# A change to a kernel

A Trainium2 kernel in raw Bass. Each change is traced through the code before it is run; then its result is given, and at the end why.

## The inputs

From the reference program:

~~~python
D_MODEL = 2048
BATCH = 1
SEQ = 256
DEPTH = 2
CHUNK = 64
QBLOCK = 128
N_A_LAYERS = DEPTH // 2
N_B_LAYERS = DEPTH - N_A_LAYERS
EXPAND = 2
W_A = EXPAND * D_MODEL
POOL_WINDOWS = (2, 4, 8, 16)
N_POOL_GROUPS = len(POOL_WINDOWS)
G_A = W_A // N_POOL_GROUPS
N_HEADS = 16
QK_NOPE = 128
QK_ROPE = 64
QK_HEAD = QK_NOPE + QK_ROPE
V_HEAD = 128
KV_LORA = 512
Q_LORA = 512
W_B = N_HEADS * V_HEAD
ROPE_THETA = 10000.0
EPS = 1e-6
DEPTH_2 = 1
HEAD_DIM = 64
A_HEADS = 16
A_KV_HEADS = 2
WINDOW = 128
BLOCK = 128
B_HEADS = 16
KV_RANK = 256
IDX_HEADS = 16
IDX_DIM = 64
TOPK_MAX = 256
NUM_BUCKETS = 32
MAX_DISTANCE = 128
D_FF = 5632
CONV_WIDTH = 3
NEG_INF = -1e30
IDX_SCALE = IDX_DIM ** -0.5 * IDX_HEADS ** -0.5
MIX_WIDTH = (A_HEADS + B_HEADS) * HEAD_DIM
A_Q = A_HEADS * HEAD_DIM
A_KV = A_KV_HEADS * HEAD_DIM
B_Q = B_HEADS * HEAD_DIM
I_Q = IDX_HEADS * IDX_DIM
IN_WIDTH = A_Q + 2 * A_KV + B_Q + KV_RANK + I_Q + IDX_DIM + IDX_HEADS
_drawn_inputs = setup_inputs
def setup_inputs(seed=0):
    out = dict(first_inputs(seed))
    for name, value in second_inputs(seed + 1).items():
        if name != "x":
            out[name + "_2"] = value
    return out
def setup_inputs(seed=0):
    import zlib
    import numpy as np
    out = dict(_drawn_inputs(seed))
    spreads = {}
    factors = {'a_norm_g': 3.294,
     'a_scale': 4.562,
     'kv_norm_g': 8.0,
     'kv_latent_g': 8.0,
     'k_norm_g': 8.0,
     'b_norm_g': 8.0,
     'b_q_latent_g': 8.0,
     'b_q_norm_g': 8.0,
     'norm_attn_2': 17.196,
     'attn_sinks_2': 64.0,
     'kv_norm_2': 64.0,
     'norm_ffn_2': 33.792,
     'conv_b_2': 62.104,
     'norm_final_2': 7.812,
     'b_mod_2': 3.54,
     'rel_bias_2': 8.0}
    for name, (base, spread) in spreads.items():
        noise = np.random.default_rng([zlib.crc32(name.encode()), seed]).standard_normal(out[name].shape)
        drawn = base * np.exp(spread * noise) if base else spread * noise
        out[name] = __import__('jax').numpy.asarray(drawn.astype(out[name].dtype))
    for name, factor in factors.items():
        out[name] = (out[name] * factor).astype(out[name].dtype)
    return out
~~~

## The kernel

This version passes the check below. Parts that the changes do not touch are left out, as marked.

~~~python
from contextlib import ExitStack
import numpy as np
import concourse.bass as bass
from concourse import mybir
F32 = mybir.dt.float32
F32R = mybir.dt.float32r
I32 = mybir.dt.int32
ALU = mybir.AluOpType
ACT = mybir.ActivationFunctionType
AX = mybir.AxisListType
P = 128
TOK = 256
HALVES = TOK // P
D = 2048
KD = D // P
EPS = 1e-6
NEG = -1e30
POOL_WINDOWS = (2, 4, 8, 16)
GROUPS = len(POOL_WINDOWS)
# ... lines 20 to 22 left out
HEADS = 16
NOPE, ROPE, VD, LORA = 128, 64, 128, 512
QK = NOPE + ROPE
CHUNK = 64
PAIRS = HEADS // 2
HD = 64
TILES = HEADS * HD // P
RANK = 256
# ... lines 31 to 36 stand in the diff
IDX_SCALE = HD ** -0.5 * HEADS ** -0.5
COL_QA, COL_KA, COL_VA, COL_QB, COL_C, COL_QI, COL_KW = 0, 1024, 1152, 1280, 2304, 2560, 3584
# ... lines 39 to 42 left out
RING = 4
AHEAD = 3
SLAB_K = 2
SLAB_N = 512
SLAB = SLAB_K * SLAB_N
SC = P + TOK
V_A_NORM, V_A_SCALE, V_KV_NORM, V_KV_LAT, V_B_NORM, V_Q_LAT = 0, 16, 48, 64, 68, 84
# ... lines 50 to 52 left out
TWO_PI_A = 6.28125
TWO_PI_B = float(np.float32(np.round((2 * np.pi - TWO_PI_A) * 2 ** 21) / 2 ** 21))
TWO_PI_C = float(2 * np.pi - TWO_PI_A - TWO_PI_B)
ROUND = 1.5 * 2 ** 23
PI_CLAMP = 3.1415925
def constants():
    q = np.arange(P)[:, None]
    parts = {}
    parts["ident"] = np.eye(P)
    parts["dup0"] = (np.arange(P)[:, None] == np.arange(P)[None] % HD)
    parts["dup1"] = (np.arange(P)[:, None] == HD + np.arange(P)[None] % HD)
    k0, k1 = np.arange(P)[None], np.arange(TOK)[None]
# ... lines 65 to 71 stand in the diff
    parts["rwindow"] = np.tile(np.array([1 / w for w in POOL_WINDOWS])[None], (P, 1))
    parts["inv_freq"] = np.tile(np.float32(10000.0) ** (-np.arange(0, ROPE, 2, dtype=np.float32) / np.float32(ROPE)), 4)[:, None]
# ... lines 74 to 76 left out
    exact = BUCKETS // 2
    large = exact + (np.log(np.maximum(n, 1).astype(np.float32) / exact) / np.log(128 / exact) * (BUCKETS - exact)).astype(np.int32)
# ... lines 79 to 85 stand in the diff
        at += a.shape[1]
    return np.ascontiguousarray(np.concatenate([a.astype(np.float32) for a in parts.values()], 1)), cols
SB_END = 229344
LOW, MOD_AT, W_AT, MID, H_AT, FAR = 16512, 73824, 82048, 114816, 148288, 181056
# ... lines 90 to 100 stand in the diff
        due = max(due, x + min(y - x, (n - a) * (y - x) // (b - a))) if n >= a else due
    return due
def ff_at(i):
    return FF_AT + (16 + 24 * (i - 1) if i else 0)
class Count:
    def __init__(self):
        self.k = 0
    def step(self, n=1):
        self.k += n
    def value(self, add=0):
        return self.k + add
    def total(self):
        return self.k
    def slot(self, ring):
        return self.k % ring
    def turn(self, ring, add=0):
        return self.k // ring + add
def two_block_kernel(nc, t, out, cols):
    fixed = ExitStack()
    with fixed:
# ... lines 121 to 128 left out
        def sem(name):
            return fixed.enter_context(nc.semaphore(name))
        low = home(LOW, MOD_AT)
# ... lines 132 to 138 stand in the diff
        rms_std = low("rms_std", [P, TOK])
        rms_inv = low("rms_inv", [P, TOK])
        mod = low("mod", [P, 6, KD])
# ... lines 142 to 148 stand in the diff
        sinks = low("sinks", [P, HEADS])
        x_sq = low("x_sq", [P, HALVES, 4])
# ... lines 151 to 153 left out
        mod_acc = home(MOD_AT, W_AT)("mod_acc", [P, D])
# ... lines 155 to 158 left out
        h_hi = h_sb("h_hi", [P, KD, TOK], F32R)
        h_lo = h_sb("h_lo", [P, KD, TOK], F32R)
        mod_sb = home(MOD_RAW_AT, SB_END)
        mod_raw = [mod_sb(f"mod_raw{s}", [P, 1024]) for s in range(MOD_RING)]
        def tab(name, a=0, b=None, rows=P):
            lo, hi = cols[name]
            return table[0:rows, lo + a:(hi if b is None else lo + b)]
        acc = [fixed.enter_context(nc.psum_tensor(f"acc{s}", [P, 4, TOK], F32)) for s in range(2)]
        sums = fixed.enter_context(nc.psum_tensor("sums", [P, 2, 512], F32))
        side = fixed.enter_context(nc.psum_tensor("side", [P, 2, 512], F32))
        rms_sum, lat_sum = sums[:, 0, 0:TOK], sums[:, 1, 0:TOK]
        acc_banks = [a[:, :, :].rearrange("p (b j) t -> p b (j t)", b=2) for a in acc]
        bias_lines = nc.dram_tensor("bias_lines", [2 * HEADS, P, SC], F32)
        pos = home(MOD_RAW_AT - 1024, MOD_RAW_AT)("pos", [P, TOK], I32)
        mid = home(MID, H_AT)
        x_tok = mid("x_tok", [P, HALVES, D])
        rows = [mid(f"vec_rows{s}", [P, P]) for s in range(4)]
        mid, far = home(MID, H_AT), home(FAR, MOD_RAW_AT - 1024)
        pool_hi = far("pool_hi", [P, 8, TOK], F32R)
        pool_lo = far("pool_lo", [P, 8, TOK], F32R)
        y_hi = far("y_hi", [P, 8, TOK], F32R)
        y_lo = far("y_lo", [P, 8, TOK], F32R)
# ... lines 181 to 186 stand in the diff
        gate_b = mid("gate_b", [P, HEADS, TOK])
        kq = [mid(f"kq{s}", [P, 4, TOK]) for s in range(2)]
# ... lines 189 to 193 left out
        mid = far = home(FAR, FAR + 16384)
# ... lines 195 to 206 left out
        kr_rot = far("kr_rot", [P, TOK])
# ... lines 208 to 214 stand in the diff
        q_hi = far("q_hi", [P, 4, TOK], F32R)
        q_lo = far("q_lo", [P, 4, TOK], F32R)
        m_kinv = far("m_kinv", [P, 2 * TOK])
        mid = home(MID, H_AT)
# ... lines 219 to 223 left out
        bias = far("bias", [P, HEADS, TOK])
# ... lines 225 to 243 left out
        mid, far = home(MID, H_AT), home(FAR, SB_END)
# ... lines 245 to 256 left out
        ident_in, table_in, vec_in, rel_in, pos_in, bias_in, bias_out, sinks_in = map(sem, (
            "ident_in", "table_in", "vec_in", "rel_in", "pos_in", "bias_in", "bias_out", "sinks_in"))
        rope_rows_in = sem("rope_rows_in")
        x_in = [sem(f"x_in{m}") for m in range(4)]
        const_set, x_turned, vec_turned, vec_ready, line_sum, line_ready = map(sem, (
            "const_set", "x_turned", "vec_turned", "vec_ready", "line_sum", "line_ready"))
# ... lines 263 to 268 left out
        y_hi_ready, y_lo_ready = map(sem, ("y_hi_ready", "y_lo_ready"))
        csilu_ready, mod_summed, mod_ready = map(sem, ("csilu_ready", "mod_summed", "mod_ready"))
        mod_landed = [sem(f"mod_landed{s}") for s in range(MOD_RING)]
        lat_sq, lat_stat, lat_std, lat_norm, lat_hi_ready, lat_lo_ready = map(sem, (
            "lat_sq", "lat_stat", "lat_std", "lat_norm", "lat_hi_ready", "lat_lo_ready"))
        angle_ready, trig_ready, kr_ready, kr_done = map(sem, ("angle_ready", "trig_ready", "kr_ready", "kr_done"))
        m_ksq, m_sq, m_swapped, m_folded, gate_ready, m_stat, m_std, m_recip, m_diag_ready, m_spread, m_kinv_ready, m_qk, m_score, m_max_ready, m_exp, m_prob_ready, \
# ... lines 276 to 282 stand in the diff
            att.append({n: sem(f"{kind}_{n}") for n in (
                "score", "max", "exp", "inv", "prob", "turned", "turned_in", "pv", "mix_hi", "mix_lo")})
        conv_silu_ready, f_hi_ready, f_lo_ready = map(sem, ("conv_silu_ready", "f_hi_ready", "f_lo_ready"))
        fin_ready, fin_turned, fin_inv = map(sem, ("fin_ready", "fin_turned", "fin_inv"))
        y_copied = sem("y_copied")
        y_scaled = [sem(f"y_scaled{m}") for m in range(4)]
        y_stored = sem("y_stored")
        dve_step = sem("dve_step")
        mod_used = sem("mod_used")
# ... lines 292 to 298 left out
        def f32(ap):
            return ap.bitcast(F32)
# ... lines 301 to 303 left out
        def _(sp):
            slabs = Count()
            def load(src, k, n):
                sp.wait_ge(lo_ready, slabs.value(1))
                s = slabs.slot(RING)
# ... lines 309 to 314 stand in the diff
            ident_cols = slice(*cols["ident"])
            assert ident_cols.start == 0
            sp.dma_start(table[:, ident_cols], t["consts"][:, ident_cols]).then_inc(ident_in, 16)
# ... lines 318 to 323 left out
            def pool_out(g):
                for m in range(4):
                    stream(a_out, G_A, g * G_A, m * SLAB_N)
            def late_vectors():
# ... lines 328 to 332 left out
                sp.dma_start(rows[3][0:3 * KF - P, :], taps[P:3 * KF, :]).then_inc(vec_in, 16)
                sp.dma_start(rows[3][3 * KF - P:4 * KF - P, :], t["conv_b_2"][0].rearrange("(r c) -> r c", c=P)).then_inc(vec_in, 16)
            for g in range(GROUPS):
                for half in range(2):
                    for r in range(0, D, SLAB_K * P):
                        load(a_in[bass.ds(r, SLAB_K * P), bass.ds(g * G_A + half * SLAB_N, SLAB_N)], SLAB_K, SLAB_N)
# ... lines 339 to 351 stand in the diff
            stream(t["b_w_in"][0], D, 0, 0)
# ... lines 353 to 372 left out
            for w in (t["w_uk_2"], t["w_uv_2"]):
                for r in range(RANK // P):
                    sp.wait_ge(lo_ready, slabs.value(1))
                    s = slabs.slot(RING)
# ... lines 377 to 382 stand in the diff
                        stream(t["w_out_2"][0], D // 2, r * (D // 2), i * 1024 + m * SLAB_N)
# ... lines 384 to 402 left out
        def _(gp):
            for row, swapped, g in ((V_KR, V_KRS, t["k_norm_g"]), (V_QR, V_QRS, t["b_q_norm_g"][0])):
                for rep in range(2):
                    gp.dma_start(rows[0][row:row + 1, rep * ROPE:(rep + 1) * ROPE], g[NOPE:QK].unsqueeze(0)).then_inc(rope_rows_in, 16)
                    for half in range(2):
                        lo = rep * ROPE + half * (ROPE // 2)
# ... lines 409 to 415 stand in the diff
            w_mod = t["w_mod_2"][0]
            loads = Count()
            for v in range(6):
                for j in range(MOD_TILES):
# ... lines 420 to 425 left out
                    if loads.total() == MOD_HELD + MOD_RING:
                        for m in range(1, 4):
                            gp.wait_ge(sq_ready, m + 1)
# ... lines 429 to 438 stand in the diff
                    pr, inv = prob[p % AHEAD], a_inv[p % AHEAD]
                    for half, (lo, hi) in enumerate(((0, P), (P, SC))):
# ... lines 441 to 449 stand in the diff
            slabs, done, macros, groups, lats = (Count() for _ in range(5))
            def split(n):
                for _ in range(n):
                    s = slabs.slot(RING)
                    act.wait_ge(raw_landed[s], slabs.turn(RING, 1) * 16)
                    act.wait_ge(slab_used, slabs.value(1))
                    act.activation(w_hi[s][:, :], raw[s][:, :], ACT.Copy).then_inc(hi_ready, 1)
                    slabs.step()
# ... lines 458 to 497 left out
            def h_part(j, shift=None, hi=h_hi):
                norms.step()
                act.wait_ge(norm_ready, norms.value())
                x = tmp[j // 2 % 2][:, j % 2 * 2:j % 2 * 2 + 2, :]
                if shift is None:
                    last = act.activation(hi[:, 2 * j:2 * j + 2, :], x, ACT.Copy)
                else:
                    for n in range(2):
                        c = 2 * j + n
                        last = act.activation(hi[:, c, :], x[:, n, :], ACT.Identity, bias=mod[:, shift, c:c + 1])
                last.then_inc(h_hi_ready, 1)
            def h_split(shift=None):
                for j in range(KD // 2):
                    h_part(j, shift)
# ... lines 512 to 522 left out
            act.activation(x_ms[:, :], x_ms[:, :], ACT.Sqrt, bias=eps[:, :], scale=1.0 / D).then_inc(std_ready, 1)
# ... lines 524 to 530 stand in the diff
            def pooled_hi(q):
                pools.step()
                act.wait_ge(pool_ready, pools.value())
                act.activation(pool_hi[:, 4 * q:4 * q + 4, :], tmp[q][:, :, :], ACT.Copy).then_inc(pool_hi_ready, 1)
# ... lines 535 to 566 stand in the diff
                for j in (2 * m, 2 * m + 1):
                    h_part(j, hi=hk_hi)
# ... lines 569 to 608 left out
            for m in range(4):
                split(8 if m < 3 else 6)
                if m == 3:
                    split_queries(2)
# ... lines 613 to 628 stand in the diff
                macros.step()
                act.wait_ge(m_pv, pairs.value(1))
                act.activation(vs[slot][:, :, :], acc[s][:, 2:4, :], ACT.Copy)
                act.activation(tmp[0][:, 0:2, :], acc[s][:, 0:2, :], ACT.Square).then_inc(m_ksq, 1)
# ... lines 633 to 701 left out
            m_hi(PAIRS - 1)
# ... lines 703 to 721 stand in the diff
            for i in range(3):
                for m in range(2):
# ... lines 724 to 734 stand in the diff
            s = product(8)
            taken(act.activation(proj[:, 24:28, :], acc[s][:, :, :], ACT.Copy))
# ... lines 737 to 739 left out
            def attention(kind):
                sm = att[kind]
                for step in range(TILES + 3):
# ... lines 743 to 752 left out
                    if step < TILES:
                        pr, a = prob[step % AHEAD], step % AHEAD
                        act.wait_ge(sm["max"], step + 1)
                        for half, (lo, hi) in enumerate(((0, P), (P, SC))):
                            for e in range(2):
                                last = act.activation(pr[:, e, lo:hi], pr[:, e, lo:hi], ACT.Exp,
                                                      bias=a_neg[a][:, half, e:e + 1], accum_out=a_sum[a][:, half, e:e + 1])
                        if kind == 0:
# ... lines 761 to 768 stand in the diff
                    act.wait_ge(idx_added, p - AHEAD + 1)
                act.activation(prob[p % AHEAD][:, :, :], acc_banks[p % 2][:, :, 0:SC], ACT.Relu).then_inc(idx_relu, 1)
            for o in ([kb[:, 4 * n:4 * n + 4, :] for n in range(2)], [vb_tok[:, n, :] for n in range(2)]):
                done.step(2)
                act.wait_ge(slab_used, done.value(RING))
# ... lines 774 to 825 left out
        def _(dve):
# ... lines 827 to 832 left out
            def link(ins):
                steps.step()
                ins.then_inc(dve_step, 1)
                dve.wait_ge(dve_step, steps.value())
# ... lines 837 to 851 left out
            def split(n):
                for _ in range(n):
                    s = slabs.slot(RING)
                    dve.wait_ge(hi_ready, slabs.value(1))
                    dve.tensor_tensor(w_lo[s][:, :], raw[s][:, :], f32(w_hi[s][:, :]), ALU.subtract).then_inc(lo_ready, 1)
                    slabs.step()
                    mod_tiles()
# ... lines 859 to 874 left out
            def col(c, n=1, rows=P):
                return vec[0:rows, c:c + n]
# ... lines 877 to 894 left out
            def norm_parts(first, gain, shift=None, inv=rms_inv[:, :], hi=h_hi, lo=h_lo):
                def part(j):
                    return tmp[j // 2 % 2][:, j % 2 * 2:j % 2 * 2 + 2, :]
                def scaled(j):
                    if first + j >= 4:
                        dve.wait_ge(h_lo_ready, first + j - 3)
                    for n in range(2):
                        c = 2 * j + n
                        if inv is not None:
                            last = dve.scalar_tensor_tensor(part(j)[:, n, :], xT[:, c, :], gain(c), inv, ALU.mult, ALU.mult)
                        else:
                            last = dve.tensor_scalar(part(j)[:, n, :], xT[:, c, :], gain(c), None, ALU.mult)
                    last.then_inc(norm_ready, 1)
                def low(j):
                    dve.wait_ge(h_hi_ready, first + j + 1)
                    c = 2 * j
                    if shift is None:
                        last = dve.tensor_tensor(lo[:, c:c + 2, :], part(j), f32(hi[:, c:c + 2, :]), ALU.subtract)
                    else:
                        for n in range(2):
                            last = dve.scalar_tensor_tensor(lo[:, c + n, :], part(j)[:, n, :], mod[:, shift, c + n:c + n + 1],
                                                            f32(hi[:, c + n, :]), ALU.add, ALU.subtract)
                    last.then_inc(h_lo_ready, 1)
                return scaled, low
            def norm(first, gain, shift=None, inv=rms_inv[:, :]):
                scaled, low = norm_parts(first, gain, shift, inv)
                scaled(0)
                scaled(1)
                for j in range(KD // 2):
                    low(j)
                    if j + 2 < KD // 2:
                        scaled(j + 2)
            sq_adds, squares = Count(), Count()
            def add_squares(m):
# ... lines 929 to 932 left out
                dve.tensor_tensor(tmp[0][:, :, :], tmp[0][:, :, :], tmp[1][:, :, :], ALU.add).then_inc(sq_added, 1)
            dve.wait_ge(vec_turned, 1)
            dve.tensor_copy(vec[:, :], side[:, 0, 0:V_ROWS]).then_inc(vec_ready, 1)
# ... lines 936 to 943 stand in the diff
                if scale is None:
                    taken(dve.tensor_tensor(xT[:, bass.ds(m, 4), :], acc[s][:, :, :], xT[:, bass.ds(m, 4), :], ALU.add))
                else:
                    for n in range(4):
                        x = flat(xT[:, bass.ds(m + n, 1), :])
                        last = dve.scalar_tensor_tensor(x, acc[s][:, n, :], mod[:, scale, bass.ds(m + n, 1)], x, ALU.mult, ALU.add)
                    taken(last)
            mods = Count()
            def take_mod(v):
                mods.step()
                dve.wait_ge(mod_summed, mods.value())
                m = flat(mod[:, bass.ds(v, 1), :])
                dve.tensor_tensor(m, side[:, 1, 0:KD], vec[:, bass.ds(v * KD + V_BMOD, KD)], ALU.add).then_inc(mod_ready, 1)
# ... lines 957 to 959 left out
            def split_to(n):
                split(n - slabs.total())
# ... lines 962 to 976 left out
            def pooled_lo(q):
# ... lines 978 to 980 left out
                dve.tensor_tensor(pool_lo[:, c, :], tmp[q][:, :, :], f32(pool_hi[:, c, :]), ALU.subtract).then_inc(pool_lo_ready, 1)
            def gate(g, q):
                s = product(4)
                for n in range(4):
# ... lines 985 to 997 stand in the diff
                    dve.wait_ge(acc_taken[macros.slot(2)], macros.turn(2, 2))
# ... lines 999 to 1009 stand in the diff
                pool(g, 0)
                split_to(at + 16)
                pooled_lo(0)
                split_to(at + 20)
# ... lines 1014 to 1026 stand in the diff
            scaled, low = norm_parts(8, lambda c: col(V_KV_NORM + c), inv=None, hi=hk_hi, lo=hk_lo)
# ... lines 1028 to 1035 stand in the diff
                scaled(2 * m + 1)
                split(1)
# ... lines 1038 to 1069 left out
            latent(kq[0], 4, V_KV_LAT, c_hi, c_lo)
            split(6)
# ... lines 1072 to 1093 stand in the diff
                dve.wait_ge(kr_ready, 1)
                dve.scalar_tensor_tensor(kr_rot[:, :], kr_raw[:, :], col(V_KR), cos[:, :], ALU.mult, ALU.mult)
                link(dve.scalar_tensor_tensor(kr_swap[:, :], kr_swap[:, :], col(V_KRS), sin[:, :], ALU.mult, ALU.mult))
                dve.tensor_tensor(kr_rot[:, :], kr_rot[:, :], kr_swap[:, :], ALU.add).then_inc(kr_done, 1)
            dve.wait_ge(line_sum, 1)
            dve.tensor_copy(lines[:, :], side[0:2 * HEADS, 1, 0:SC]).then_inc(line_ready, 1)
            for m in range(4):
# ... lines 1101 to 1108 stand in the diff
                if m >= 2:
# ... lines 1110 to 1207 left out
            dve.wait_ge(mod_ready, 6)
            dve.scalar_tensor_tensor(gain2[:, :], mod[:, 4, :], 1.0, col(V_NORM_FFN, KD), ALU.add, ALU.mult)
            for i in range(3):
                split(16)
# ... lines 1212 to 1220 stand in the diff
            split(2)
            done.step(8 + 2)
            macros.step(2)
            dve.wait_ge(side_done, 2)
# ... lines 1225 to 1228 left out
            def attention(kind):
# ... lines 1230 to 1246 left out
                def reciprocals(p):
# ... lines 1248 to 1251 left out
                    dve.reciprocal(a_inv[a][:, :, :], a_sum[a][:, :, :]).then_inc(sm["inv"], 1)
                def mix_low(p):
# ... lines 1254 to 1260 stand in the diff
                    if 0 <= step - 1 < TILES:
# ... lines 1262 to 1265 left out
            dve.tensor_copy(idx[:, 0:P], tab("causal_mask", P, TOK))
            link(dve.tensor_copy(idx[:, P:SC], tab("causal_mask")))
# ... lines 1268 to 1377 left out
        def _(pe):
# ... lines 1379 to 1382 left out
            def mm(o, lhsT, rhs, start=False, stop=False):
                return pe.matmul(o, lhsT, rhs, start=start, stop=stop, skip_group_check=True)
            def w_slot(k, n):
                s = slabs.slot(RING)
                hi = w_hi[s][:, 0:k * n].rearrange("p (k n) -> p k n", k=k)
                lo = w_lo[s][:, 0:k * n].rearrange("p (k n) -> p k n", k=k)
                pe.wait_ge(lo_ready, slabs.value(RING + 1))
                return hi, lo
            def set_free():
                s = macros.slot(2)
# ... lines 1393 to 1399 stand in the diff
                    if before:
                        before(s)
                    for i, (c0, rows) in enumerate(tiles):
                        o = a[0:rows, i, :]
                        for kk in range(k):
                            x = s * k + kk + x0
                            first = s == 0 and kk == 0 and i % 2 == 0
                            end = s == n_slabs - 1 and kk == k - 1 and (i % 2 == 1 or i == len(tiles) - 1)
# ... lines 1408 to 1413 stand in the diff
            def sum_squares(k_tiles, o, x, first, end):
# ... lines 1415 to 1449 left out
            def mod_sum():
                mods.step()
                pe.wait_ge(mod_used, mods.value() * MOD_TILES)
                if mods.total() > 1:
                    pe.wait_ge(mod_ready, mods.value())
# ... lines 1455 to 1460 stand in the diff
                    pe.wait_ge(pool_lo_ready, pools.value(s // 2 + 1))
# ... lines 1462 to 1484 stand in the diff
            def latent_sum(x, k):
                lats.step()
                pe.wait_ge(lat_sq, lats.value())
                sum_squares(k, lat_sum, x, True, True).then_inc(lat_stat, 1)
            def query_latent(s):
                h_ready(16)(s)
# ... lines 1491 to 1506 stand in the diff
            def m_keys(between=None):
                a = acc[set_free()]
                for s in range(2):
                    hi, lo = w_slot(2, 512)
# ... lines 1511 to 1616 left out
            mod_sum()
# ... lines 1618 to 1625 stand in the diff
            for n in range(2):
# ... lines 1627 to 1771 left out
    consts, cols = constants()
# ... lines 1773 to 1780 left out
~~~

## The check

Each version is built for the chip and then run in the instruction-level simulator with its race detector on. The run must end, and the outputs must be finite and agree with the reference within bounds. A version can fail by a data race, a semaphore race, a deadlock, NaN or inf, wrong values, a read of memory that it has not written, or a refusal by the build. The simulator fills memory that was never written with NaN and refuses most reads of bytes that still belong to an earlier tile.

## Change 1, to the kernel above

~~~diff
--- before.py
+++ after.py
@@ -31,6 +31,7 @@
 TOPK = 64
 WINDOW = 128
 BUCKETS = 32
+WINDOW_ROW, CAUSAL_ROW = 32, 64
 DFF = 5632
 KF = DFF // P
 FBLOCKS = DFF // 512
@@ -65,7 +66,6 @@
     parts["chunk_mask"] = np.concatenate([np.where(k0 // CHUNK <= q // CHUNK, 0, NEG),
                                           np.where(k1 // CHUNK <= (q + P) // CHUNK, 0, NEG)], 1)
     dist = q + P - k1
-    parts["window_mask"] = np.where((dist >= 0) & (dist < WINDOW), 0, NEG)
     parts["causal_mask"] = np.where(dist >= 0, 0, NEG)
     t = np.arange(PAD)
     parts["rcount"] = np.tile(np.concatenate([1 / np.minimum(t + 1, w) for w in POOL_WINDOWS])[None], (P, 1))
@@ -79,7 +79,13 @@
     bucket = np.where(n < exact, n, np.minimum(large, BUCKETS - 1))
     onehot = np.zeros((P, SC))
     onehot[bucket[n >= 0], np.arange(SC)[n >= 0]] = 1
+    onehot[WINDOW_ROW] = np.where((n >= 0) & (n < WINDOW), 0, NEG)
+    onehot[CAUSAL_ROW] = np.where(n >= 0, 0, NEG)
     parts["onehot"] = onehot
+    mask_rows = np.zeros((P, 2 * HEADS))
+    mask_rows[WINDOW_ROW, :HEADS] = 1
+    mask_rows[CAUSAL_ROW, HEADS:] = 1
+    parts["mask_rows"] = mask_rows
     cols, at = {}, 0
     for name, a in parts.items():
         cols[name] = (at, at + a.shape[1])
@@ -90,11 +96,13 @@
 MOD_RING = 3
 MOD_RAW_AT = SB_END - MOD_RING * 4096
 GROUP_AT = [0] + [40 + 56 * g for g in range(GROUPS)]
+GATE_AT = [16, 72, 128, 168]
+GATED_AT = [40, 96, 152, 192]
 MOD_TILES = 2 * KD
 KV_AT, PAIRS_AT, OUT_AT, IN2_AT, MIX_AT, FF_AT = 224, 273, 305, 337, 399, 431
-MOD_PACE = ((4, 0), (64, 32), (70, 32), (124, 64), (130, 64), (184, 96), (190, 96), (206, 106), (241, 106), (269, 128),
+MOD_PACE = ((16, 0), (62, 32), (74, 32), (122, 64), (134, 64), (188, 96), (202, 96), (214, 104), (241, 104), (268, 128),
             (279, 128), (333, 160), (343, 160), (383, 192))
-MOD_HELD = 106
+MOD_HELD = 104
 def mod_due(n):
     due = 0
     for (a, x), (b, y) in zip(MOD_PACE, MOD_PACE[1:]):
@@ -132,7 +140,7 @@
         xT = low("xT", [P, KD, TOK])
         raw = [low(f"raw{s}", [P, SLAB]) for s in range(RING)]
         tmp = [low(f"tmp{s}", [P, 4, TOK]) for s in range(2)]
-        table = low("table", [P, t["consts"].shape[1]])
+        table = low("table", [P, cols["mask_rows"][0]])
         vec = low("vec", [P, V_ROWS])
         ones = low("ones", [P, TOK])
         eps = low("eps", [P, 1])
@@ -142,7 +150,7 @@
         gain1 = low("gain1", [P, KD])
         gain2 = low("gain2", [P, KD])
         silu_c = low("silu_c", [P, KD])
-        rel = low("rel", [BUCKETS, 2 * HEADS])
+        rel = low("rel", [3 * BUCKETS, 2 * HEADS])
         lines = low("lines", [2 * HEADS, SC])
         cos = low("cos", [P, TOK])
         sin = low("sin", [P, TOK])
@@ -181,6 +189,7 @@
         gate_a = mid("gate_a", [P, 8, TOK])
         csum = mid("csum", [P, 4, PAD + TOK])
         first16 = mid("first16", [P, 4, PAD])
+        y_two = [(y_hi, y_lo), (mid("y_mid_hi", [P, 8, TOK], F32R), mid("y_mid_lo", [P, 8, TOK], F32R))]
         hk_hi = home(FAR, FAR + 16384)("hk_hi", [P, KD, TOK], F32R)
         hk_lo = home(MID, MID + 16384)("hk_lo", [P, KD, TOK], F32R)
         mid = home(MID, H_AT)
@@ -208,7 +217,7 @@
         kr_sq = far("kr_sq", [ROPE, TOK])
         qr = [far(f"qr{s}", [P, TOK]) for s in range(2)]
         vs = [far(f"vs{s}", [P, HALVES, 2 * VD]) for s in range(2)]
-        angle = [v[:, n, :] for v in vs for n in range(2)]
+        angle = [a[:, :] for a in (sin, cos, rms_std, rms_inv)]
         far = home(FAR + 16384, MOD_RAW_AT - 1024)
         c_hi = far("c_hi", [P, 4, TOK], F32R)
         c_lo = far("c_lo", [P, 4, TOK], F32R)
@@ -276,7 +285,7 @@
             m_turned, m_turned_in, m_pv, m_out_ready, m_mix_hi, mix_lo = map(sem, (
                 "m_ksq", "m_sq", "m_swapped", "m_folded", "gate_ready", "m_stat", "m_std", "m_recip", "m_diag_ready", "m_spread", "m_kinv_ready", "m_qk", "m_score", "m_max_ready",
                 "m_exp", "m_prob_ready", "m_turned", "m_turned_in", "m_pv", "m_out_ready", "m_mix_hi", "mix_lo"))
-        side_done, side_taken, bias_ready = map(sem, ("side_done", "side_taken", "bias_ready"))
+        side_done, side_taken = map(sem, ("side_done", "side_taken"))
         idx_dots, idx_relu, idx_added = map(sem, ("idx_dots", "idx_relu", "idx_added"))
         att = []
         for kind in ("win", "sel"):
@@ -309,6 +318,24 @@
                 sp.dma_start(raw[s][:, 0:k * n].rearrange("p (k n) -> p k n", k=k),
                              src.rearrange("(k p) n -> p k n", p=P)).then_inc(raw_landed[s], 16)
                 slabs.step()
+                n = slabs.total()
+                if PAIRS_AT < n <= PAIRS_AT + 2 * HEADS:
+                    bias_store(n - PAIRS_AT - 1)
+                if OUT_AT + 10 < n <= OUT_AT + 10 + HEADS:
+                    bias_load(0, n - OUT_AT - 11)
+            def bias_store(h):
+                if h == 0:
+                    sp.wait_ge(line_ready, 1)
+                sp.dma_start(bias_lines[h:h + 1, :, :], lines[h:h + 1, :].unsqueeze(1).broadcast_to([1, P, SC])).then_inc(bias_out, 16)
+            def bias_load(kind, h):
+                if h == 0:
+                    sp.wait_ge(bias_out, 16 * 2 * HEADS)
+                    if kind == 0:
+                        sp.wait_ge(mix_lo, PAIRS)
+                    else:
+                        sp.wait_ge(att[0]["max"], TILES)
+                sp.dma_start(bias[:, h, :], bass.AP(tensor=bias_lines, offset=(kind * HEADS + h) * P * SC + P - 1,
+                                                    ap=[[SC - 1, P], [1, TOK]])).then_inc(bias_in, 16)
             def stream(w, rows, row0, col0, n=SLAB_N):
                 for r in range(0, rows, SLAB_K * P):
                     load(w[bass.ds(row0 + r, SLAB_K * P), bass.ds(col0, n)], SLAB_K, n)
@@ -339,13 +366,14 @@
                         if slabs.total() == 2:
                             late_vectors()
                         if slabs.total() == RING:
-                            sp.dma_start(table[:, P:], t["consts"][:, P:]).then_inc(table_in, 16)
-                if g:
+                            sp.dma_start(table[:, P:], t["consts"][:, P:cols["mask_rows"][0]]).then_inc(table_in, 16)
+                if 0 < g < GROUPS - 1:
                     pool_out(g - 1)
                 for half in range(2):
                     stream(a_in, D, 0, g * G_A + (W_A + half * SLAB_N))
                 for half in range(2):
                     stream(a_group, G_A, g * G_A, half * SLAB_N)
+            pool_out(GROUPS - 2)
             pool_out(GROUPS - 1)
             stream(t["kv_w_a"], D, 0, 0)
             load(t["kv_w_a"][:, LORA:LORA + ROPE], KD, ROPE)
@@ -377,6 +405,8 @@
                     sp.dma_start(raw[s][:, :].rearrange("p (h d) -> p h d", d=HD),
                                  w[0, :, r * P:(r + 1) * P, :].rearrange("h p d -> p h d")).then_inc(raw_landed[s], 16)
                     slabs.step()
+            for h in range(HEADS):
+                bias_load(1, h)
             for r in range(2):
                 for i in range(2):
                     for m in range(2):
@@ -409,7 +439,8 @@
                         frm = NOPE + (1 - half) * (ROPE // 2)
                         gp.dma_start(rows[0][swapped:swapped + 1, lo:lo + ROPE // 2],
                                      g[frm:frm + ROPE // 2].unsqueeze(0)).then_inc(rope_rows_in, 16)
-            gp.dma_start(rel[:, :], t["rel_bias_2"][:, :]).then_inc(rel_in, 16)
+            gp.dma_start(rel[0:BUCKETS, :], t["rel_bias_2"][:, :]).then_inc(rel_in, 16)
+            gp.dma_start(rel[BUCKETS:3 * BUCKETS, :], t["consts"][BUCKETS:3 * BUCKETS, slice(*cols["mask_rows"])]).then_inc(rel_in, 16)
             gp.dma_start(pos[:, :], t["positions"][0:1, :].broadcast_to([P, TOK])).then_inc(pos_in, 16)
             gp.dma_start(sinks[:, :], t["attn_sinks_2"][0:1, :].broadcast_to([P, HEADS])).then_inc(sinks_in, 16)
             gp.wait_ge(csilu_ready, 1)
@@ -429,10 +460,6 @@
                             if m > 1:
                                 gp.wait_ge(sq_added, m - 1)
                             gp.tensor_tensor(k_sq[0][:, :, :], k_sq[0][:, :, :], k_sq[m][:, :, :], ALU.add).then_inc(sq_added, 1)
-            def bias_mask(kind, n):
-                gp.wait_ge(bias_in, 16 * (n + 1))
-                gp.tensor_tensor(bias[:, :, :], bias[:, :, :],
-                                 tab(kind).unsqueeze(1).broadcast_to([P, HEADS, TOK]), ALU.add).then_inc(bias_ready, 1)
             def scale(kind):
                 for p in range(TILES):
                     gp.wait_ge(att[kind]["inv"], p + 1)
@@ -441,9 +468,7 @@
                         for e in range(2):
                             last = gp.tensor_scalar(pr[:, e, lo:hi], pr[:, e, lo:hi], inv[:, half, e:e + 1], 1.0, ALU.mult, ALU.mult)
                     last.then_inc(att[kind]["prob"], 1)
-            bias_mask("window_mask", 0)
             scale(0)
-            bias_mask("causal_mask", 1)
             scale(1)
         @block.scalar
         def _(act):
@@ -524,7 +549,10 @@
             split(RING - 1)
             act.wait_ge(vec_ready, 1)
             act.activation(silu_c[:, :], vec[:, V_C:V_C + KD], ACT.Silu).then_inc(csilu_ready, 1)
-            h_split()
+            for j in range(KD // 2):
+                h_part(j)
+                if j >= 3:
+                    split(1)
             pools = Count()
             def split_to(n):
                 split(n - slabs.total())
@@ -535,32 +563,41 @@
             def gate_silu(q):
                 s = product(8)
                 taken(act.activation(gate_a[:, 4 * q:4 * q + 4, :], acc[s][:, :, :], ACT.Silu))
-            def y_split(q):
+            def y_split(g, q):
                 done.step(4)
                 act.wait_ge(acc_taken[macros.slot(2)], macros.turn(2, 2))
                 macros.step()
-                act.activation(y_hi[:, 4 * q:4 * q + 4, :], tmp[q][:, :, :], ACT.Copy).then_inc(y_hi_ready, 1)
+                hi = y_two[g == 2][0]
+                act.activation(hi[:, 4 * q:4 * q + 4, :], tmp[q][:, :, :], ACT.Copy).then_inc(y_hi_ready, 1)
             for g in range(GROUPS):
                 at = GROUP_AT[g]
                 if g:
                     split_to(at + 1)
-                    y_split(0)
+                    y_split(g - 1, 0)
                     split_to(at + 5)
-                    y_split(1)
+                    y_split(g - 1, 1)
                 split_to(at + 15)
                 pooled_hi(0)
                 split_to(at + 23)
                 pooled_hi(1)
-                done.step(32 if g else 16)
-                macros.step(6 if g else 2)
+                outs = 0 < g < GROUPS - 1
+                done.step(32 if outs else 16)
+                macros.step(6 if outs else 2)
                 for q in range(2):
-                    split_to(GROUP_AT[g + 1] - 12 + 8 * q)
+                    split_to(GATE_AT[g] + 12 + 8 * q)
                     gate_silu(q)
+                if g == 0:
+                    split_to(at + 38)
+                    act.wait_ge(angle_ready, 1)
+                    act.activation(sin[:, :], sin[:, :], ACT.Sin)
+                    act.activation(cos[:, :], cos[:, :], ACT.Sin).then_inc(trig_ready, 1)
+            split_to(GATED_AT[GROUPS - 1] + 1)
+            y_split(GROUPS - 1, 0)
+            split_to(GATED_AT[GROUPS - 1] + 5)
+            y_split(GROUPS - 1, 1)
+            done.step(16)
+            macros.step(4)
             at = GROUP_AT[GROUPS]
-            split_to(at + 1)
-            y_split(0)
-            split_to(at + 5)
-            y_split(1)
             sqrt_table()
             for m in range(4):
                 split_to(at + 9 + 4 * m)
@@ -613,16 +650,7 @@
                 done.step(8)
                 after_taken()
                 act.activation(gate_b[:, 4 * m:4 * m + 4, :], tmp[m % 2][:, :, :], ACT.Silu).then_inc(gate_ready, 1)
-                if m == 1:
-                    act.wait_ge(angle_ready, 1)
-                    act.activation(sin[:, :], angle[0], ACT.Sin)
-                    act.activation(cos[:, :], angle[1], ACT.Sin).then_inc(trig_ready, 1)
-            def bias_store(n):
-                h = slice(n * HEADS // 2, (n + 1) * HEADS // 2)
-                act.dma_start(bias_lines[h, :, :], lines[h, :].unsqueeze(1).broadcast_to([HEADS // 2, P, SC])).then_inc(bias_out, 16)
             latent_split(kq[0], q_hi, 4)
-            act.wait_ge(line_ready, 1)
-            bias_store(0)
             pairs = Count()
             def m_stage_k(slot):
                 s = product(2)
@@ -703,19 +731,10 @@
             split(1)
             done.step(32)
             macros.step(4)
-            def bias_load(n):
-                act.dma_start(bias[:, :, :], bass.AP(tensor=bias_lines, offset=n * HEADS * P * SC + P - 1,
-                                                     ap=[[SC - 1, P], [P * SC, HEADS], [1, TOK]])).then_inc(bias_in, 16)
             sqrt_table()
             for m in range(4):
                 split_to(OUT_AT + min(13 + 8 * m, 36))
                 square_added(m)
-                if m == 0:
-                    bias_store(1)
-                if m == 2:
-                    act.wait_ge(bias_out, 32)
-                    act.wait_ge(mix_lo, PAIRS)
-                    bias_load(0)
             sq_adds.step(2)
             root()
             h_split(0)
@@ -724,11 +743,8 @@
                     split(8)
                     s = product(8)
                     taken(act.activation(proj[:, bass.ds(i * 8 + m * 4, 4), :], acc[s][:, :, :], ACT.Copy))
-                if i == 0:
-                    bias_store(2)
             act.activation(tmp[0][:, 0:2, :], proj[:, T_C:T_C + 2, :], ACT.Square).then_inc(lat_sq, 1)
             lats.step()
-            bias_store(3)
             split(4)
             latent_split(tmp[1], lat_hi, 2)
             split(4)
@@ -761,8 +777,6 @@
                             last = act.activation(a_exp[a][:, :, :], a_gap[a][:, :, :], ACT.Exp)
                         last.then_inc(sm["exp"], 1)
             attention(0)
-            act.wait_ge(bias_out, 64)
-            bias_load(1)
             for p in range(TILES):
                 act.wait_ge(idx_dots, p + 1)
                 if p >= AHEAD:
@@ -936,8 +950,14 @@
             norms.step()
             dve.wait_ge(vec_ready, 1)
             dve.wait_ge(x_spread, 1)
-            norm(0, lambda c: col(V_A_NORM + c), inv=rms_sum)
-            split(RING - 1)
+            scaled, low = norm_parts(0, lambda c: col(V_A_NORM + c), inv=rms_sum)
+            scaled(0)
+            scaled(1)
+            for j in range(KD // 2):
+                low(j)
+                split(1)
+                if j + 2 < KD // 2:
+                    scaled(j + 2)
             link(dve.memset(csum[:, :, 0:PAD], 0.0))
             def add_product(n_slabs, m, scale=None):
                 s = product(n_slabs)
@@ -985,13 +1005,32 @@
                     last = dve.scalar_tensor_tensor(tmp[q][:, n, :], acc[s][:, n, :], col(V_A_SCALE + 8 * g + 4 * q + n),
                                                     gate_a[:, 4 * q + n, :], ALU.mult, ALU.mult)
                 taken(last)
-            def y_low(q):
+            def y_low(g, q):
                 ys.step()
                 dve.wait_ge(y_hi_ready, ys.value())
                 c = slice(4 * q, 4 * q + 4)
-                dve.tensor_tensor(y_lo[:, c, :], tmp[q][:, :, :], f32(y_hi[:, c, :]), ALU.subtract).then_inc(y_lo_ready, 1)
+                hi, lo = y_two[g == 2]
+                dve.tensor_tensor(lo[:, c, :], tmp[q][:, :, :], f32(hi[:, c, :]), ALU.subtract).then_inc(y_lo_ready, 1)
+            def rope_angles():
+                dve.wait_ge(pos_in, 16)
+                dve.wait_ge(table_in, 16)
+                link(dve.tensor_copy(angle[2], pos[:, :]))
+                link(dve.tensor_scalar(angle[2], angle[2], tab("inv_freq"), None, ALU.mult))
+                for n, quarter in ((0, 0.0), (1, 0.25)):
+                    link(dve.tensor_scalar(angle[3], angle[2], float(1 / (2 * np.pi)), quarter, ALU.mult, ALU.add))
+                    link(dve.tensor_scalar(angle[3], angle[3], ROUND, None, ALU.add))
+                    link(dve.tensor_scalar(angle[3], angle[3], -ROUND, None, ALU.add))
+                    link(dve.scalar_tensor_tensor(angle[n], angle[3], -TWO_PI_A, angle[2], ALU.mult, ALU.add))
+                    link(dve.scalar_tensor_tensor(angle[n], angle[3], -TWO_PI_B, angle[n], ALU.mult, ALU.add))
+                    link(dve.scalar_tensor_tensor(angle[n], angle[3], -TWO_PI_C, angle[n], ALU.mult, ALU.add))
+                    link(dve.tensor_scalar(angle[n], angle[n], quarter * float(2 * np.pi), None, ALU.add))
+                    last = dve.tensor_scalar(angle[n], angle[n], PI_CLAMP, -PI_CLAMP, ALU.min, ALU.max)
+                    if n == 0:
+                        link(last)
+                        split(4)
+                last.then_inc(angle_ready, 1)
             def gated(g):
-                at = GROUP_AT[g + 1]
+                at = GATED_AT[g]
                 split_to(at)
                 for _ in range(2):
                     done.step(8)
@@ -999,11 +1038,11 @@
                     macros.step()
                 gate(g, 0)
                 split_to(at + 2)
-                y_low(0)
+                y_low(g, 0)
                 split_to(at + 4)
                 gate(g, 1)
                 split_to(at + 6)
-                y_low(1)
+                y_low(g, 1)
             for g in range(GROUPS):
                 at = GROUP_AT[g]
                 split_to(at + 12)
@@ -1014,13 +1053,20 @@
                 pool(g, 1)
                 split_to(at + 24)
                 pooled_lo(1)
-                if g:
+                if g == 0:
+                    split_to(at + 26)
+                    rope_angles()
+                if 0 < g < GROUPS - 1:
                     for m in range(4):
                         split_to(at + 24 + 4 * m)
                         add_product(4, 4 * m)
-                        if (g, m) in ((1, 3), (2, 3)):
-                            take_mod(g - 1)
+                    take_mod(g - 1)
                 gated(g)
+            for m in range(4):
+                split_to(GATED_AT[GROUPS - 1] + 8 + 4 * m)
+                add_product(4, 4 * m)
+                if m == 0:
+                    take_mod(2)
             def added():
                 by = macros.total() - 1
                 dve.wait_ge(acc_taken[by % 2], by // 2 + 2)
@@ -1028,8 +1074,6 @@
             dve.wait_ge(y_lo_ready, ys.value())
             for m in range(4):
                 split_to(GROUP_AT[GROUPS] + 8 + 4 * m)
-                if m == 0:
-                    take_mod(2)
                 add_product(4, 4 * m)
                 added()
                 scaled(2 * m)
@@ -1072,22 +1116,6 @@
             dve.wait_ge(lat_lo_ready, 1)
             s = product(8)
             taken(dve.tensor_tensor(kq[0][:, :, :], acc[s][:, :, :], inv4, ALU.mult))
-            def rope_angles():
-                dve.wait_ge(pos_in, 16)
-                link(dve.tensor_copy(angle[2], pos[:, :]))
-                link(dve.tensor_scalar(angle[2], angle[2], tab("inv_freq"), None, ALU.mult))
-                for n, quarter in ((0, 0.0), (1, 0.25)):
-                    link(dve.tensor_scalar(angle[3], angle[2], float(1 / (2 * np.pi)), quarter, ALU.mult, ALU.add))
-                    link(dve.tensor_scalar(angle[3], angle[3], ROUND, None, ALU.add))
-                    link(dve.tensor_scalar(angle[3], angle[3], -ROUND, None, ALU.add))
-                    link(dve.scalar_tensor_tensor(angle[n], angle[3], -TWO_PI_A, angle[2], ALU.mult, ALU.add))
-                    link(dve.scalar_tensor_tensor(angle[n], angle[3], -TWO_PI_B, angle[n], ALU.mult, ALU.add))
-                    link(dve.scalar_tensor_tensor(angle[n], angle[3], -TWO_PI_C, angle[n], ALU.mult, ALU.add))
-                    link(dve.tensor_scalar(angle[n], angle[n], quarter * float(2 * np.pi), None, ALU.add))
-                    last = dve.tensor_scalar(angle[n], angle[n], PI_CLAMP, -PI_CLAMP, ALU.min, ALU.max)
-                    if n == 0:
-                        link(last)
-                last.then_inc(angle_ready, 1)
             def rope_keys():
                 dve.wait_ge(trig_ready, 1)
                 link(dve.tensor_scalar(sin[:, :], sin[:, :], tab("rope_sign"), None, ALU.mult))
@@ -1101,8 +1129,6 @@
                 split(8 if m < 3 else 6)
                 if m == 3:
                     split_queries(2)
-                if m == 1:
-                    rope_angles()
                 if m == 2:
                     rope_keys()
                 s = product(8)
@@ -1212,9 +1238,9 @@
                 done.step(16)
                 macros.step(2)
             split(4)
-            take_mod(5)
             latent(tmp[1], 2, V_KV_NORM2, lat_hi, lat_lo, src=lambda n: proj[:, T_C + n, :], inv=cos)
             split(4)
+            take_mod(5)
             dve.wait_ge(side_done, 1)
             dve.tensor_copy(flat(ka_dup[:, :, :]), side[:, 0, :])
             dve.tensor_copy(flat(va_tok[:, :, :]), side[:, 1, 0:TOK]).then_inc(side_taken, 1)
@@ -1254,7 +1280,7 @@
                     dve.wait_ge(sm["mix_hi"], p + 1)
                     c = p + kind * TILES
                     dve.tensor_tensor(h_lo[:, c, :], sums[:, p % 2, 0:TOK], f32(h_hi[:, c, :]), ALU.subtract).then_inc(sm["mix_lo"], 1)
-                dve.wait_ge(bias_ready, kind + 1)
+                dve.wait_ge(bias_in, 16 * HEADS * (kind + 1))
                 for step in range(TILES + 3):
                     if step < TILES:
                         softmax(step)
@@ -1393,7 +1419,7 @@
                 pe.wait_ge(acc_taken[s], macros.turn(2, 1))
                 macros.step()
                 return s
-            def gemm(n_slabs, x_hi, x_lo, tiles, k=SLAB_K, n=SLAB_N, before=None, x0=0):
+            def gemm(n_slabs, x_hi, x_lo, tiles, k=SLAB_K, n=SLAB_N, before=None, x0=0, between=None):
                 a = acc[set_free()]
                 for s in range(n_slabs):
                     hi, lo = w_slot(k, n)
@@ -1408,6 +1434,8 @@
                             mm(o, hi[:, kk, c0:c0 + rows], x_hi[:, x, :], start=first)
                             mm(o, hi[:, kk, c0:c0 + rows], x_lo[:, x, :])
                             last = mm(o, lo[:, kk, c0:c0 + rows], x_hi[:, x, :], stop=end)
+                        if between and i < len(tiles) - 1:
+                            between(s)
                     last.then_inc(slab_used, 1)
                     slabs.step()
             four = [(i * P, P) for i in range(4)]
@@ -1455,6 +1483,23 @@
                 for n in range(KD):
                     last = mm(side[:, 1, n:n + 1], mod_acc[:, n * P:(n + 1) * P], ones[:, 0:1], start=n == 0, stop=n == KD - 1)
                 last.then_inc(mod_summed, 1)
+            def mod_columns(first):
+                mods.step()
+                at = Count()
+                def between(s):
+                    n = at.total()
+                    if s < first or n == KD:
+                        return
+                    if n == 0:
+                        pe.wait_ge(mod_used, mods.value() * MOD_TILES)
+                        pe.wait_ge(mod_ready, mods.value())
+                        if mods.total() > 3:
+                            pe.wait_ge(line_ready, 1)
+                    last = mm(side[:, 1, n:n + 1], mod_acc[:, n * P:(n + 1) * P], ones[:, 0:1], start=n == 0, stop=n == KD - 1)
+                    if n == KD - 1:
+                        last.then_inc(mod_summed, 1)
+                    at.step()
+                return between
             pools, ys = Count(), Count()
             def pooled(s):
                 if s % 2 == 0:
@@ -1462,23 +1507,24 @@
             def gated(s):
                 if s % 2 == 0:
                     pe.wait_ge(y_lo_ready, ys.value(s // 2 + 1))
-            def pool_out(sum_after=None):
+            def pool_out(g, sums_at=()):
+                hi, lo = y_two[g == 2]
+                between = mod_columns(0) if sums_at else None
                 for m in range(4):
-                    gemm(4, y_hi, y_lo, four, before=gated)
-                    if m == sum_after:
-                        mod_sum()
+                    gemm(4, hi, lo, four, before=gated, between=between if m in sums_at else None)
                 ys.step(2)
             for g in range(GROUPS):
                 for m in range(2):
                     gemm(8, h_hi, h_lo, four, before=h_ready(0))
-                if g:
-                    pool_out(sum_after=g)
+                if 0 < g < GROUPS - 1:
+                    pool_out(g - 1, sums_at=(2, 3))
                 for m in range(2):
                     gemm(8, h_hi, h_lo, four)
                 for m in range(2):
                     gemm(4, pool_hi, pool_lo, four, before=pooled)
                 pools.step(2)
-            pool_out()
+            pool_out(GROUPS - 2, sums_at=(0, 1))
+            pool_out(GROUPS - 1)
             gemm(8, hk_hi, hk_lo, four, before=h_ready(8))
             norm_sums([k_sq[0]], 3)
             gemm(1, hk_hi, hk_lo, [(0, ROPE)], k=KD, n=ROPE)
@@ -1491,16 +1537,14 @@
                 if s == 3:
                     latent_sum(kq[1], 4)
             gemm(8, h_hi, h_lo, four, before=query_latent)
-            pe.wait_ge(rel_in, 16)
+            pe.wait_ge(rel_in, 32)
             pe.wait_ge(table_in, 16)
             pe.wait_ge(mod_ready, 4)
-            mm(side[0:2 * HEADS, 1, 0:SC], rel[:, :], tab("onehot", rows=BUCKETS), start=True, stop=True).then_inc(line_sum, 1)
-            for i in range(2):
-                for m in range(2):
-                    gemm(8, h_hi, h_lo, four)
+            mm(side[0:2 * HEADS, 1, 0:SC], rel[0:CAUSAL_ROW + 1, :], tab("onehot", rows=CAUSAL_ROW + 1), start=True, stop=True).then_inc(line_sum, 1)
+            for m in range(3):
+                gemm(8, h_hi, h_lo, four)
+            gemm(8, h_hi, h_lo, four, between=mod_columns(2))
             latent_sum(kq[1], 4)
-            pe.wait_ge(line_ready, 1)
-            mod_sum()
             pairs, heads = Count(), Count()
             pe.wait_ge(lat_lo_ready, 1)
             pe.wait_ge(kr_done, 1)
@@ -1618,8 +1662,7 @@
             for i in range(3):
                 for m in range(2):
                     gemm(8, h_hi, h_lo, four, before=h_ready(24))
-            mod_sum()
-            gemm(8, h_hi, h_lo, four, before=lambda s: s == 2 and latent_sum(tmp[0], 2))
+            gemm(8, h_hi, h_lo, four, before=lambda s: s == 2 and latent_sum(tmp[0], 2), between=mod_columns(0))
             by = macros.total() - 2
             pe.wait_ge(acc_taken[by % 2], by // 2 + 2)
             pe.wait_ge(mod_ready, 7)
~~~

### Trace

1. Inventory, in diff order.
- Constants: `window_mask` goes; `onehot` gains rows 32 and 64; `mask_rows` is last.
- `GATE_AT`, `GATED_AT`, `MOD_PACE`, `MOD_HELD` 104.
- `table` ends before `mask_rows`; `rel` becomes 96 rows.
- `y_two` adds a pair in MID; `angle` aliases sin, cos, rms_std, rms_inv.
- `bias_ready` removed; SP takes 32 `bias_store` and 2x16 `bias_load` DMAs.
- Pool outs: those of groups 2 and 3 both follow group 3.
- gp: second `rel` DMA; masks gone.
- act/DVE: interleaved first norm, earlier rope angles, moved gates and adds, moved `take_mod(2)` and `take_mod(5)`.
- PE: `between` hook, `mod_columns`, `rel_in` 32, K=65 line matmul.

2. Mask values. `rel[0:CAUSAL_ROW + 1, :]` reads rows 0 to 64. Rows 0-31 come from `rel_bias_2`, rows 32-95 from the new DMA of `consts[32:96]`, and `pe.wait_ge(rel_in, 32)` needs both in full. Onehot rows 33-63 are zero. Row 32 multiplies 1 for heads 0-15, row 64 for 16-31. `bias_load` reads line index 127-p+j, constant along q-k, so a mask depending on n alone suits; n's own line is left out, but `bucket[n >= 0]` shows it is signed. A masked entry is -1e30 plus a small finite term. Values agree with the old addition.

3. Table width. `table` now ends at `cols["mask_rows"][0]`, and the DMA copies the same width. Every remaining `tab` name precedes that column. LOW shrinks by 256 columns; `rel` keeps its 128 bytes a partition.

4. MID space. gate_a 8192, csum 4*272*4 = 4352 (PAD 16, by `first16`), first16 256, the y_mid pair 16384: 29184 bytes of 33472. Does `hk_lo` (MID to +16384) hit y_mid_hi (+12800 on) while PE reads it? The first `low` follows `add_product` at split 216, whose product needs PE past slab 212. `pool_out(GROUPS - 2)` covers 192-208, so its reads are finished. The far y_hi for group 3 was last read by `pool_out(1)` in group 2, and act's `done` wait covers that.

5. Slab order. Group 3: a_in 152-168, gates 168-184, a_group 184-192, outs 192-208 and 208-224. Act's `GATE_AT[3] + 12 + 8q` is 180 and 188, past products ending 176 and 184. For g=3 `outs` is false, so done +16 and macros +2, then 2 gates, 2 y_splits, then +16/+4. DVE: pool 2, gates 2, group products 2, adds 4, then the final 4. PE issues the same sequence, so slot parity holds. `ys` reaches 5,6 for pool_out(2) and 7,8 for pool_out(3).

6. Can group 3 stall? PE's first out product needs gate(3,0), reached by DVE at split 192, which needs slab 187 used. The second needs gate(3,1) at split 196, needing slab 191. Third: add m0 at 200, needing 195. Each is already behind PE, so no cycle appears.

7. `mod_columns`. `between` runs for i=0..2, three times a slab. Mod 1: m=2 gives 12, m=3 gives the last 4. Start is only at n=0 and clears bits only in side bank 1; acc groups lie in other banks. The Trainium skill's PSUM page says bits clear per 2 KiB bank and quadrant, so the interleaving is sound. Mod 4 starts at s=2: 18 calls against 16. Mod 6 has 24.

8. Pace. PE wants 32 tiles at slab 64 (DVE due at 62), 64 at 120 (due at 122; DVE may split up to 124), 96 at 192 (188), 128 at 267 (268), 192 at 385 (383). New tiles begin after 74, 134, 202 and 279, beyond each sum's end. gp's pause at load 107 matches the held 104.

9. `pe.wait_ge(mod_ready, mods.value())` now also applies to mod 1. Does it need take_mod(0), which itself waits for the sum? The old mod 2 waits for 2 with only take_mod(0) printed before it, and the line matmul waits for 4 after three takes. So one further increment exists before mod 2. Its line is left out; whether it precedes mod 1 is not visible. The offset fits an early use of the bank, but this stays open.

10. Bank reuse. Mod 4 waits `line_ready`, set after DVE's read of side bank 1. Mod 6's take follows DVE's second `split(4)`; PE's side products still wait for `mod_ready` 7. `latent_sum` at s=2 uses the sums bank, and DVE's latent does not wait for the take.

11. First norm. Act splits slabs 0-2, then 3..7 after h_part 3..7. DVE splits slab j after low(j). Act's slab 4 needs slab 0 used: PE needs only h_lo 1 and lo 0. Slab 7 needs slab 3, with h_lo 4 done before. No cycle.

12. Rope. `rope_angles` waits for `pos_in` and `table_in`; RAW pairs are `link`ed, and split(4) follows a link. The first norm used rms_sum, not rms_inv. Act waits `angle_ready` at 38; DVE has reached 30 by then without needing act past 36. rope_keys waits `trig_ready`. Printed latent uses of cos come later; the default buffer is left out.

13. Bias DMAs. Stores run on SP at slabs 274-305 after `line_ready`, whose matmul sits at slab 241. `bias_out` 16*32 = 512 is the full total, so no partial count passes. Load 0 waits `mix_lo` PAIRS at slab 316; DVE finishes the pairs at 312 splits. Load 1 waits `att[0]["max"]` 8, after all bias reads of kind 0. `bias_in` thresholds 256 and 512 are full totals; kind 1 cannot fill the first, since its max wait follows it.

14. Does SP's wait for max starve attention(0)? DVE's splits are 341+48+4+4+2 = 399 = MIX_AT, so all w_uk/w_uv slabs are already loaded. Act takes kb after attention(0), holding the four slots, so w_out splits are not expected inside it. Attention's inner lines are left out.

15. Weighing. Counts, spaces and full-total waits close. The riskiest access is y_mid_hi under hk_lo, closed by `add_product` ahead of `scaled`/`low`. The remaining risk is a deadlock at mod 1's new `mod_ready` wait, on an unprinted increment. The forecast is a pass.

Verdict before the run: it passes the check (chance of passing: 75 in 100).

### Result

The version passed the check. It also gave the right result on a Trainium2 chip.

## Why change 1 passed

A near version deadlocked:

~~~text
DeadlockException: Deadlock detected!
simulate(): machine quiescent with 20 timeline(s) still parked — deadlock:
  core 0 I-1694: parked on SemWait { wait: SyncWait { sync_type: semaphore, id: 221, ant_name: Some("mod_used"), wait_mode: sem_ge_imm, wait_value: Some(1), wait_reg: None }, receive_overhead_ns: 8 }
  core 0 I-220: parked on SemWait { wait: SyncWait { sync_type: semaphore, id: 105, ant_name: Some("lo_ready"), wait_mode: sem_ge_imm, wait_value: Some(9), wait_reg: None }, receive_overhead_ns: 0 }
[cut]
~~~

From that version to this one:

~~~diff
--- before.py
+++ after.py
@@ -550,5 +550,8 @@
             act.wait_ge(vec_ready, 1)
             act.activation(silu_c[:, :], vec[:, V_C:V_C + KD], ACT.Silu).then_inc(csilu_ready, 1)
-            h_split()
+            for j in range(KD // 2):
+                h_part(j)
+                if j >= 3:
+                    split(1)
             pools = Count()
             def split_to(n):
~~~

The easiest place to break is the first norm. DVE now calls `split(1)` after each `low(j)`, and that split waits on `hi_ready`, which act raises in this norm only in its own `split`. Act therefore has to interleave too: `if j >= 3:` with `split(1)`.

The near version keeps DVE's interleave but has act run `h_split()`. Splits after `low(0)` to `low(2)` use the three slabs of `split(RING - 1)`. The split after `low(3)` needs one slab more. Act is then heading for `h_part(5)`, which needs `scaled(5)`. DVE issues that only after the blocked split, so each waits on the other. In this version act splits right after `h_part(3)`, which is also what `low(3)` needs, so each later slab arrives in turn.

The message fits as a consequence. `lo_ready` at 9 is what `slabs.value(RING + 1)` gives PE for slab 4, or `slabs.value(1)` gives SP for its ninth load. The parked `mod_used` wait for 1 likely follows as well, since in the printed code DVE calls `mod_tiles()` only inside `split`. The printed part of the message names neither act nor DVE. The cycle comes from the code's in-order waits.

The trace in hindsight. The forecast was right. Step 11 decided it, but thinly: it did not work the wait after `low(3)`. Its "Act splits slabs 0-2, then 3..7" is likely one slab low. Loads and PE waits imply `lo_ready` starts at 4, so parking at 9 implies four slabs already split, one of them in left-out lines. That gives 1 to 3, then 4 to 8. Its "DVE splits slab j after low(j)" is likely one low for the same reason, slab j + 1; the no-cycle finding survives.

The pass settles step 9's doubt: an unprinted increment of `mod_ready` does precede mod 1. Steps 2, 12 and 14 rest partly on left-out lines; the start of 341 in step 14 is not printed. Step 15 ranked `y_mid_hi` under `hk_lo` riskiest; the near run shows the split interleave was at least as exposed.

To carry over. When splits move inside one engine's loop of mutual handshakes, walk the partner engine's queue at the first trip whose wait exceeds the slabs already prepared, and check that its matching split stands before its first wait that the blocked engine meets only after the blocked split.
